# Sequence-model trunk: gated recurrence, spatial gating, attention and feed-forward layers

A Trainium2 kernel in Tile, and a series of changes to it. Each change is traced through the code, then its result is given.

The activations stay in SBUF as `xT`, and every projection except the one in `forget` runs on the tensor engine as three F32R products of high and low halves that accumulate in `pm` PSUM banks. Much of the vector and scalar work is written as Python generators; each `tick()` resumes every generator in `flight` once, in list order, and admits new ones up to `depth[0]`. In `mixer_ab`, `hgrn` handles one recurrence head: diagonal products into `dg`, seven levels of scaled copies in `E`, level products into `within` and `xps`, and an output product `op` that reads `st`, `s128`, `s1` and a value tile `itok`. Heads start at least `PACE` steps apart and share two `px` banks and a few rotating SBUF tags. The framework turns the order of reads and writes in the code into semaphores, and `add_manual_dep` adds ordering edges such as those of `held` and `tied`.

## The inputs

The reference program's inputs, by name, type and shape:

~~~text
x: float32 [1, 256, 2048]
mix_norm: float32 [2, 2048]
ab_w_in: float32 [1, 2048, 6144]
ab_sp_w: float32 [1, 8, 128, 128]
ab_sp_b: float32 [1, 8, 128]
ab_v_norm: float32 [1, 1024]
hgrn_gamma: float32 [3, 1024]
hgrn_o_norm: float32 [1, 128]
ab_w_out: float32 [1, 2048, 2048]
c_w_in: float32 [1, 2048, 8208]
c_b_f: float32 [1, 16]
c_q_norm: float32 [1, 128]
c_k_norm: float32 [1, 128]
c_w_out: float32 [1, 2048, 2048]
ffn_norm: float32 [2, 2048]
ffn_w_up: float32 [2, 2048, 11264]
ffn_conv_w: float32 [2, 3, 11264]
ffn_conv_b: float32 [2, 11264]
ffn_w_down: float32 [2, 5632, 2048]
~~~

## The kernel

This version passes the check below. Parts that the changes do not touch are left out, as marked.

~~~python
import math
from contextlib import ExitStack
import concourse.bass as bass
import concourse.tile as tile
from concourse import mybir
from concourse._compat import with_exitstack
F32 = mybir.dt.float32
F32R = mybir.dt.float32r
U16 = mybir.dt.uint16
AF = mybir.ActivationFunctionType
ALU = mybir.AluOpType
AX = mybir.AxisListType
P = 128
S = 256
D = 2048
KT = D // P
NH = 8
CH = 16
HID = 5632
HT = HID // P
STEPS = ((3, 1), (3, 1), (3, 2), (2, 0))
BLK = 32
LAG = 6
LOW = 64
WAIT = 4
PACE = 4
EPS = 1e-6
WARM = 8
FETCH = {0: (0, 1), 1: (1, 1), 2: (2, 2), 4: (4, 2), 6: (6, 2), 8: (8, 2), 10: (10, 2), 12: (12, 2), 14: (14, 2)}
LANE = 64
SMALL = 4
LEVELS = (64, 32, 16, 8, 4, 2, 1)
NL = len(LEVELS)
MCOLS = 2 * (NL + 1) * P
C_MIX, C_FFN, C_GAM = 0, 32, 64
C_ON, C_VN, C_QN, C_KN, C_BF = 88, 89, 97, 98, 99
C_CW = 100
C_CB = C_CW + 2 * 3 * 2 * HT
NPP = C_CB + 2 * 2 * HT
K_ID, K_TRI, K_CM, K_REV = 0, 128, 256, 384
NK = K_REV + P
LNEXP = "natural_log_exp_and_others"
TABLE = {AF.Ln: LNEXP, AF.Exp: LNEXP, AF.Sigmoid: "sigmoid_and_others",
         AF.Gelu: "gelu_and_others", AF.Silu: "silu_and_others"}
@with_exitstack
def tile_trunk(ctx: ExitStack, tc: tile.TileContext, x, pp_d, cst_d, mlev_d, msk_d,
               w_v, w_f, w_g, w_i, w_q, w_u, w_abo, w_cf, w_cqkv, w_cg, w_co, w_up, w_dn, spw_d, spb_d, out):
    nc = tc.nc
    V, SC, PE = nc.vector, nc.scalar, nc.tensor
    cp = ctx.enter_context(tc.tile_pool(name="cp", bufs=1))
    wp = ctx.enter_context(tc.tile_pool(name="wp", bufs=4))
    apool = ctx.enter_context(tc.tile_pool(name="ap", bufs=KT))
    tp = ctx.enter_context(tc.tile_pool(name="tp", bufs=2))
    pm = ctx.enter_context(tc.tile_pool(name="pm", bufs=4, space=bass.MemoryType.PSUM))
    count = [0]
    def nm(base):
        count[0] += 1
        return f"{base}_{count[0]}"
    xT = []
    xload = []
    for c0, n in ((0, 1), (1, 1), (2, 2), (4, 2), (6, 2), (8, 4), (12, 4)):
        t = cp.tile([P, n, S], F32, tag=f"x{c0}", name=f"x{c0}")
# ... lines 63 to 65 left out
    pp = cp.tile([P, -(-NPP // LANE) * LANE], F32, tag="pp", name="pp")
    cst = cp.tile([P, NK], F32, tag="cst", name="cst")
    ones = cp.tile([P, P], F32, tag="ones", name="ones")
    one1 = cp.tile([P, LANE], F32, tag="one1", name="one1")[:, 0:1]
# ... lines 70 to 75 left out
    def act(out_, in_, func, **kw):
        name = TABLE.get(func)
        if name is not None and name != epoch["set"]:
            ld = SC.preload_act_table_set(name)
            for o in epoch["ops"]:
                tc.add_manual_dep(ld.ins, o.ins.name, order, reason="table order")
            epoch.update(set=name, load=ld, ops=[ld])
        r = SC.activation(out_, in_, func, **kw)
        if name is not None:
            tc.add_manual_dep(r.ins, epoch["load"].ins.name, order, reason="table order")
            epoch["ops"].append(r)
        return r
    def view(ap, off, *dims):
        return bass.AP(ap.tensor, ap.offset + off, [list(ap.ap[0])] + [list(d) for d in dims])
    def back(ap):
        return view(ap, P - 1, (-1, P))
    def turned(ap):
        return view(ap, 0, (1, 2), (2, P))
    def bank():
        return psum["pool"].tile([P, 512], F32, tag="px", name=nm("px"), bufs=psum["banks"])
    def banks(stack, n):
        psum.update(pool=stack.enter_context(tc.tile_pool(name=nm("px"), bufs=1, space=bass.MemoryType.PSUM)), banks=n)
        return psum["pool"]
# ... lines 99 to 101 left out
    def tick():
        steps[0] += 1
        while queue and len(flight) < depth[0]:
            flight.append(queue.pop(0))
        for g in list(flight):
            if next(g, flight) is flight:
                flight.remove(g)
    depth = [2]
    def start(g):
        if next(g, g) is not g:
            flight.append(g)
    warm = pm.tile([P, 512], F32, tag="pm", name="warm")
    for i in range(WARM):
        PE.matmul(warm[:, 0:P], ones, ones, start=True, stop=True)
    def drain():
        while flight or queue:
            tick()
    deep = {"pool": None, "turn": 0, "dma": None}
    def in_turn(r):
        if deep["dma"] is not None:
            tc.add_manual_dep(r.ins, deep["dma"].ins.name, order, reason="queue order")
        deep["dma"] = r
    def fetch_x(k):
        if k in FETCH:
            c0, n = FETCH[k]
            t, i, _ = part[c0]
            in_turn(nc.sync.dma_start(t[:, i:i + n], x[:, c0:c0 + n, :]))
    def three(n):
        deep["turn"] += 1
        if deep["pool"] is not None and deep["turn"] > 12 and deep["turn"] % 2:
            pool, nw, ns = deep["pool"], 2, 2
        else:
            pool, nw, ns = wp, 4, 3
        w = pool.tile([P, n], F32, tag="w", name=nm("w"), bufs=nw)
        wh = pool.tile([P, n], F32R, tag="wh", name=nm("wh"), bufs=ns)
        wl = pool.tile([P, n], F32R, tag="wl", name=nm("wl"), bufs=ns)
        return w, wh, wl
    def halves(w, wh, wl):
        r = deep["wh"] = SC.activation(wh, w, AF.Copy)
        deep["wl"] = V.tensor_tensor(wl, w, wh.bitcast(F32), ALU.subtract)
        return r
    def weights(src, n, rows=None):
        w, wh, wl = three(n)
        nc.sync.dma_start(w if rows is None else w.rearrange("p (m c) -> p m c", m=rows), src)
        halves(w, wh, wl)
        return wh, wl
    def project_first(wsrc, norm, then):
        ps = [[pm.tile([P, 512], F32, tag="pm", name=nm("pm")) for _ in range(2)] for _ in range(2)]
        def piece(k, c, g, wh, wl, ks, T):
            for i in ks:
                a = norm.a[k + i]
                for j, (o, t) in enumerate(((0, wh), (0, wl), (S, wh))):
                    PE.matmul(ps[g][T], a[:, o + T * P:o + (T + 1) * P], t[:, i * 512:(i + 1) * 512],
                              start=k + i + j == 0, stop=k + i == KT - 1 and j == 2)
# ... lines 156 to 188 left out
        for g in range(2):
            for k in range(KT // 2, KT, 2):
                if g == 0:
                    fetch_x(k)
                    for i in range(2):
                        norm.feed_split(k + i)
                if "hold" in deep:
                    tick()
                w, wh, wl = three(1024)
                in_turn(nc.sync.dma_start(w, wsrc[g][:, k * 512:(k + 2) * 512]))
                r = halves(w, wh, wl)
                if "hold" not in deep:
                    deep["hold"] = r
                    then()
                for T in range(2):
                    piece(k, 2, g, wh, wl, range(2), T)
            yield ps[g]
        deep["dma"] = None
    def project(wsrc, acts, chunks=(8, 8), k0=0, run=2, narrow=False):
        ps = pm.tile([P, 512], F32, tag="pm", name=nm("pm"))
        nk = sum(chunks)
        done = 0
        for c in chunks:
# ... lines 212 to 214 left out
            for k1 in range(0, c, run):
# ... lines 216 to 223 left out
                for k in ks:
                    PE.matmul(ps, wh[:, k * P:(k + 1) * P], acts[done + k],
                              start=done + k == 0, stop=False, skip_group_check=True)
                for k in ks:
                    deep["last"] = PE.matmul(ps[:, S:2 * S], wl[:, k * P:(k + 1) * P], acts[done + k][:, 0:S],
                                             start=False, stop=done + k == nk - 1, skip_group_check=True)
            done += c
        return ps
    def project_tok(wsrc, norm, room=None):
        ps = [pm.tile([P, 512], F32, tag="pm", name=nm("pm")) for _ in range(2)]
        for k in range(0, KT, 2):
            tick()
            wh, wl = weights(wsrc[:, k * 512:(k + 2) * 512], 1024)
            if room is not None:
                ar = room()
                for i in range(2):
                    nc.gpsimd.tensor_copy(ar[:, i * S:(i + 1) * S].rearrange("p (u n) -> p u n", u=2),
                                          view(norm.a[k + i], S - 1, (S, 2), (-1, P)))
            for T in range(2):
                for i in range(2):
                    a = norm.a[k + i]
                    ah, al = a[:, T * P:(T + 1) * P], a[:, S + T * P:S + (T + 1) * P]
                    if T and room is not None:
                        ah, al = ar[:, i * S:i * S + P], ar[:, i * S + P:(i + 1) * S]
                    h, l = (t[:, i * 512:(i + 1) * 512] for t in (wh, wl))
                    PE.matmul(ps[T], ah, h, start=k + i == 0, stop=False)
                    PE.matmul(ps[T], ah, l, start=False, stop=False)
                    deep["last"] = PE.matmul(ps[T], al, h, start=False, stop=k + i == KT - 1)
        return ps
    def project_four(w4, acts, n, k0=0, ks=None, ps=None, more=False):
        begun = ps is not None
        ps = ps or [pm.tile([P, 512], F32, tag="pm", name=nm("pm")) for _ in range(2)]
        ks = ks or range(0, n, 2)
        for k in ks:
# ... lines 258 to 260 left out
            for T in range(2):
                for i in range(2):
                    a = acts(k + i) if callable(acts) else acts[k + i]
                    ah, al = a[:, T * P:(T + 1) * P], a[:, S + T * P:S + (T + 1) * P]
                    h, l = (view(t, i * P, (2 * P, 4), (1, P)) for t in (wh, wl))
                    PE.matmul(ps[T], ah, h, start=not begun and k + i == ks[0], stop=False)
                    PE.matmul(ps[T], ah, l, start=False, stop=False)
                    deep["mm"] = deep["last"] = PE.matmul(ps[T], al, h, start=False,
                                                          stop=not more and k + i == ks[-1] + 1)
        return ps
    def transposed(src, tmp, dst, queues=(nc.sync, nc.gpsimd)):
        for T in range(2):
            V.transpose(tmp.rearrange("p (b m i t) -> p b m i t", b=4, m=4, t=2)[:, :, :, :, T],
                        src(T).rearrange("p (m b j) -> p b m j", m=4, b=4))
        n = 2 * BLK
        for a in range(4):
            for b in range(4):
                queues[(a + b) % len(queues)].dma_start(dst[BLK * b:BLK * (b + 1), :, a * n:(a + 1) * n],
                                  tmp[BLK * a:BLK * (a + 1), b * 4 * n:(b + 1) * 4 * n]
                                  .rearrange("p (m r) -> p m r", m=4))
    def fold(ps):
        t = tp.tile([P, S], F32, tag="ev", name=nm("ev"), bufs=3)
        SC.activation(t, ps[:, S:2 * S], AF.Copy)
        V.tensor_tensor(t, ps[:, 0:S], t, ALU.add)
        return t
    def project_norm(wsrc, acts, R, out=None, run=2):
        t = fold(project(wsrc, acts, run=run))
        if out is None:
            out = t
        V.tensor_tensor(out, t, R, ALU.mult)
        return out
# ... lines 292 to 310 left out
    def held(r, last="wh"):
        tc.add_manual_dep(r.ins, deep[last].ins.name, order, reason="not before")
    def split_pairs(dst, src, gain=None):
        src = view(src, 0, (2, 2), (1, 2), (4, P // 2))
        h, lo = (dst[:, i * S:(i + 1) * S].rearrange("p (t u n) -> p t u n", t=2, u=2) for i in range(2))
        r = SC.activation(h, src, AF.Copy, scale=1.0 if gain is None else gain)
        if gain is None:
            V.tensor_tensor(lo, src, h.bitcast(F32), ALU.subtract)
        else:
            for t in range(2):
                V.scalar_tensor_tensor(lo[:, t], src[:, t], gain, h[:, t].bitcast(F32), ALU.mult, ALU.subtract)
        return r
    def rsq(dst, src, n):
        tag = "sq" if dst.shape[-1] == S else "rm"
        cols = dst.shape[-1] if dst.shape[-1] == S else LANE // math.prod(dst.shape[1:-1])
        m, t = (tp.tile(list(dst.shape[:-1]) + [max(cols, dst.shape[-1])], F32, tag=tag, name=nm(n_))
                [..., 0:dst.shape[-1]] for n_ in ("rm", "rt"))
        V.tensor_scalar(m, src, 1.0 / n, EPS, ALU.mult, ALU.add)
        act(dst, m, AF.Ln)
        act(dst, dst, AF.Exp, scale=-0.5)
        V.scalar_tensor_tensor(t, dst, -0.5, dst, ALU.mult, ALU.mult)
        V.tensor_tensor(t, t, m, ALU.mult)
        V.scalar_tensor_tensor(dst, t, 1.5, dst, ALU.add, ALU.mult)
    def sumsq(dst, src, sq):
        V.tensor_tensor(sq, src, src, ALU.mult)
        V.tensor_reduce(dst, sq.rearrange("p (h d) -> p h d", d=P), AX.X, ALU.add)
    class Norm:
        def __init__(self, col, turn=False):
            self.col = col
            self.turn = turn
            self.Rt = None
            self.a = [None] * KT
            self.acc = cp.tile([P, S], F32, tag="acc", name=nm("acc"), bufs=2)
            self.n = 0
        def feed_split(self, k, eng=SC):
            a = apool.tile([P, 512], F32R, tag="a", name=nm("a"), bufs=KT)
            split(a, xT[k], pp[:, self.col + k:self.col + k + 1], eng, self.turn)
            self.a[k] = a
        def feed_square(self, k, eng=None):
            if self.n == 0:
                r = SC.activation(self.acc, xT[k], AF.Square)
            else:
                sq = tp.tile([P, S], F32, tag="sq", name=nm("sq"))
                r = SC.activation(sq, xT[k], AF.Square)
            if "mm" not in deep:
                tc.add_manual_dep(r.ins, deep["hold"].ins.name, order, reason="not before")
            if self.n:
                (eng or V).tensor_tensor(self.acc, self.acc, sq, ALU.add)
            self.n += 1
        def feed(self, k):
            self.feed_split(k)
            self.feed_square(k)
        def finish_tok(self):
            p2 = bank()
            for T in range(2):
                lhs = self.acc[:, T * P:(T + 1) * P] if not self.turn else view(self.acc, T, (2, P))
                r = PE.matmul(p2[:, 2 * T:2 * T + 2], lhs, ones[:, 0:2], start=True, stop=True)
                if "mm" in deep:
                    tc.add_manual_dep(r.ins, deep["mm"].ins.name, order, reason="not before")
            Rt = cp.tile([P, LANE], F32, tag="Rt", name=nm("Rt"), bufs=2)[:, 0:2]
            yield
            yield
            rsq(Rt, p2[:, 0:4].rearrange("p (t two) -> p t two", two=2)[:, :, 0], D)
            self.Rt = Rt
        def finish(self, tok=False):
            ps = bank()
            PE.matmul(ps[:, 0:S], ones, self.acc, start=True, stop=True)
            R = cp.tile([P, S], F32, tag="R", name=nm("R"), bufs=2)
            rsq(R, ps[:, 0:S], D)
            if not tok:
                return R
            for _ in self.finish_tok():
                pass
            return R, self.Rt
    def add_x(m, ps):
        t = tp.tile([P, S], F32, tag="ev", name=nm("ev"), bufs=3)
        SC.activation(t, ps[:, S:2 * S], AF.Copy)
        V.tensor_tensor(xT[m], xT[m], ps[:, 0:S], ALU.add)
        V.tensor_tensor(xT[m], xT[m], t, ALU.add)
# ... lines 390 to 407 left out
    def mixer_ab(norm):
        es = ExitStack()
        hp = es.enter_context(tc.tile_pool(name="hp", bufs=1))
        px = banks(es, 2)
        def quad(n):
            return hp.tile([P, 512], F32R, tag="two", name=nm(n), bufs=2 * NH)
        def keep(n):
            return hp.tile([P, S], F32, tag="mg" if n == "mg" else "lf", name=nm(n), bufs=NH)
        gv, late = [], []
        def finish():
            for k in range(KT):
                norm.feed_square(k)
                if k % 2:
                    yield
            late.extend(norm.finish(tok=True))
        for g, ps in enumerate(project_first(w_v, norm, lambda: queue.append(finish()))):
            v = hp.tile([P, 2, 512], F32, tag="tok", name=nm("gv"), bufs=2)
            gv.append(v)
            if g == 0:
                SC.activation(v[:, 0], ps[0], AF.Copy)
                SC.activation(v[:, 1], ps[1], AF.Copy)
            else:
                drain()
                R, Rt = late
                last = ps
        A = norm.a
        def fetch_late(*args):
            r = SC.dma_start(*args)
            tc.add_manual_dep(r.ins, deep["hold"].ins.name, order, reason="queue order")
        fetch_late(cst, cst_d)
        fetch_late(pp[:, C_FFN:C_CW], pp_d[:, C_FFN:C_CW])
        def wide(n):
            return hp.tile([P, 1024], F32, tag="QK", name=nm(n), bufs=2)
        wt = [wide("wt").rearrange("p (h c) -> p h c", h=NH) for _ in range(2)]
        fetch_late(wt[0], spw_d)
        fetch_late(wt[1], spb_d.partition_broadcast(P))
        fetch_late(pp[:, C_CW:NPP], pp_d[:, C_CW:NPP])
        msk = hp.tile([P, NL * P], U16, tag="msk", name="msk")
        kst = hp.tile([P, NL * P], F32, tag="smk", name="kst", bufs=1)
        fetch_late(kst, msk_d)
        V.tensor_copy(msk, kst)
        V.tensor_tensor(wt[0], wt[0], cst[:, K_TRI:K_TRI + P].unsqueeze(1)
                        .to_broadcast([P, NH, P]), ALU.mult)
        mg = [keep("mg") for _ in range(NH)]
        def mix(h):
            ps = bank()
            for c in range(2):
                d0 = (h % 4) * P
                PE.matmul(ps[:, c * P:(c + 1) * P], gv[h // 4][:, c, d0:d0 + P], wt[0][:, h],
                          start=True, stop=True)
            V.scalar_tensor_tensor(mg[h].rearrange("p (c t) -> p c t", c=2),
                                   ps[:, 0:S].rearrange("p (c t) -> p c t", c=2),
                                   pp[:, C_VN + h:C_VN + h + 1],
                                   wt[1][:, h].unsqueeze(1).to_broadcast([P, 2, P]),
                                   ALU.mult, ALU.add)
        ss = hp.tile([P, LANE], F32, tag="ss", name="ss")
        def mixes():
            for g in (1, 0):
                yield
                for T in range(2):
                    held(act(gv[g][:, T], last[T] if g else gv[0][:, T], AF.Gelu, scale=Rt[:, T:T + 1]))
            for g in (1, 0):
                for T in range(2):
                    i = (2 * g + T) * 4
                    j = hp.tile([P, 512], F32, tag="smk", name=nm("junk"), bufs=1)
                    held(V.tensor_tensor(j, gv[g][:, T], gv[g][:, T], ALU.mult), "wl")
                    V.tensor_reduce(ss[:, i:i + 4], j.rearrange("p (h d) -> p h d", d=P), AX.X, ALU.add)
                    yield
            yield
            rsq(ss[:, 0:2 * NH], ss[:, 0:2 * NH], P)
            bound()
            for g in range(2):
                yield
                for T in range(2):
                    i = (2 * g + T) * 4
                    v4 = gv[g][:, T].rearrange("p (h d) -> p h d", d=P)
                    held(V.tensor_tensor(v4, v4, ss[:, i:i + 4].unsqueeze(2).to_broadcast([P, 4, P]),
                                         ALU.mult), "wl")
            yield
            yield
            for h in range(NH):
                mix(h)
                yield
        ps = bank()
        PE.matmul(ps[:, 0:2], cst[:, K_REV:K_REV + P], Rt, start=True, stop=True)
        Rr = hp.tile([P, LANE], F32, tag="Rr", name="Rr")[:, 0:2]
        V.tensor_copy(Rr[:, 0:1], Rt[:, 0:1])
        V.tensor_copy(Rr[:, 1:2], ps[:, 1:2])
        gam = pp[:, C_GAM:C_GAM + 3 * NH]
        gm = hp.tile([P, LANE], F32, tag="gm", name="gm")
        mx, sm_, lb, omlb = (gm[:, i * NH:(i + 1) * NH] for i in range(4))
        ge = gm[:, 4 * NH:7 * NH]
        g3 = [gam[:, i * NH:(i + 1) * NH] for i in range(3)]
        e3 = [ge[:, i * NH:(i + 1) * NH] for i in range(3)]
        def bound():
            V.tensor_tensor(mx, g3[0], g3[1], ALU.max)
            V.tensor_tensor(mx, mx, g3[2], ALU.max)
            for i in range(3):
                V.tensor_tensor(e3[i], g3[i], mx, ALU.subtract)
            act(ge, ge, AF.Exp)
            V.tensor_tensor(omlb, e3[1], e3[2], ALU.add)
            V.tensor_tensor(sm_, omlb, e3[0], ALU.add)
            V.reciprocal(sm_, sm_)
            V.tensor_tensor(omlb, omlb, sm_, ALU.mult)
            V.tensor_tensor(lb, e3[0], sm_, ALU.mult)
            V.tensor_scalar(lb, lb, 2.0 ** -63, None, ALU.max)
        queue.append(mixes())
        lf, kq = [], []
        def gates(j, z):
            for _ in range(LAG):
                yield
            for i in range(4):
                l = keep("lf")
                t = hp.tile([P, 4, P], F32, tag="two", name=nm("kq"), bufs=2 * NH)
                first, second = view(z, i * S, (2, P)), view(z, (i + 1) * S - 1, (-2, P))
                held(act(l[:, 0:P], first, AF.Sigmoid))
                act(l[:, P:S], second, AF.Sigmoid)
                act(t[:, 0], first, AF.Sigmoid, scale=-1.0)
                act(t[:, 3], second, AF.Sigmoid, scale=-1.0)
                h = len(kq)
                ks = view(t, 0, (3 * P, 2), (1, P))
                V.tensor_scalar(ks, ks, omlb[:, h:h + 1], None, ALU.mult)
                lf.append(l)
                kq.append(t)
                yield
        for j in range(2):
            ps = project_four(w_f[4 * j:4 * j + 4], A, KT)
            z, tmp = (hp.tile([P, 1024], F32, tag="E", name=nm(n), bufs=2) for n in ("zf", "tmp"))
            for T in range(2):
                SC.activation(z[:, T * 512:(T + 1) * 512], ps[T], AF.Copy, scale=Rt[:, T:T + 1])
            t = hp.tile([P, 1024], F32, tag="o", name=nm("turn"), bufs=2)
            transposed(lambda T: z[:, T * 512:(T + 1) * 512], tmp, t.rearrange("p (m t) -> p m t", m=4))
            queue.append(gates(j, t))
        yB = [None] * KT
        depth[0] = 4
        itoks, left, os_ = [], [NH], []
        def tied(r):
            tc.add_manual_dep(r.ins, deep["last"].ins.name, order, reason="not before")
        H = P // 2
        sts = [hp.tile([P, 2, P], F32, tag=f"st{i}", name=f"st{i}") for i in range(3)]
        for st in sts:
            V.memset(st[H:P, 0, 0:H], 0.0)
            V.memset(st[0:H, 1, H:P], 0.0)
        within = [px.tile([P, 512], F32, tag=f"lv{i}", name=f"lv{i}") for i in range(2)]
        for w in within:
            V.memset(w, 0.0)
        first = [0]
        def hgrn(h):
            l, t = lf[h], kq[h]
            d0 = (h % 4) * P
            while steps[0] < first[0]:
                yield
            first[0] = steps[0] + PACE
            yield
            yield
            SC.activation(l, l, AF.Identity, bias=lb[:, h:h + 1], scale=omlb[:, h:h + 1])
            st = sts[h % 3]
            dg = bank()
            for T in range(2):
                for r in (0, H):
                    PE.matmul(dg[r:r + H, T * H:(T + 1) * H], t[:, 3 * T, r:r + H], t[:, 2 - T, r:r + H],
                              start=True, stop=True)
            for r in (0, H):
                V.tensor_tensor(st[r:r + H, :, r:r + H], dg[r:r + H, 0:P].rearrange("p (a b) -> p a b", a=2),
                                ident[r:r + H, r:r + H].unsqueeze(1).to_broadcast([H, 2, H]), ALU.mult)
            yield
            V.tensor_tensor(t[:, 1:3], t[:, 1:3], view(l, P, (-P, 2), (1, P)), ALU.mult)
            E = hp.tile([P, NL, 2, P], F32, tag="E", name=nm("E"), bufs=2)
            tot = l
            tots = hp.tile([P, S], F32, tag="tot", name=nm("tot"), bufs=1)
            for li in reversed(range(NL)):
                n = LEVELS[li]
                m = P // n
                for sl in range(2):
                    two = P + n if sl else 3 * P + n
                    SC.activation(E[:, li, sl].rearrange("p (b two n) -> p b two n", two=2, n=n),
                                  view(t, P * sl, (2 * n, 64 // n), (two, 2), (1, n)), AF.Copy)
                if li:
                    both = view(t, 0, (2 * P + n, 2), (2 * n, P // n), (1, n))
                    V.tensor_tensor(both, both, view(tot, 1, (-1, 2), (2, m), (0, n)), ALU.mult)
                    nt = tots[:, S - 2 * m:S - m]
                    V.tensor_tensor(nt, view(tot, 0, (2, m)), view(tot, 1, (2, m)), ALU.mult)
# ... lines 590 to 592 left out
                    V.tensor_tensor(even, even, view(tot, 1, (m, 2), (0, n)), ALU.mult)
                if n in (4, 16):
                    yield
            for _ in range(4):
                yield
            for li in reversed(range(1, NL)):
                d = within[(li - 1) // 4]
                for r in (0, H):
                    c = (li - 1) % 4 * P + r
                    tied(PE.matmul(d[r:r + H, c:c + H], E[:, li, 0, r:r + H], E[:, li, 1, r:r + H],
                                   start=True, stop=True))
            xps = bank()
            for r in (0, H):
                tied(PE.matmul(xps[r:r + H, P:P + H], E[:, 0, 0, r:r + H], E[:, 0, 1, H - r:P - r],
                               start=True, stop=True))
            tied(PE.matmul(xps[:, 0:P], t[:, 0], t[:, 1], start=True, stop=True))
            s128 = hp.tile([P, P], F32, tag="s128", name=nm("s128"), bufs=3)
            SC.activation(back(s128), xps[:, 0:P], AF.Copy)
            for r in (0, H):
                SC.activation(st[r:r + H, r // H, H - r:P - r], xps[r:r + H, P:P + H], AF.Copy)
            for li in reversed(range(1, NL)):
                n = LEVELS[li]
                c = (li - 1) % 4 * P
                sv = view(st[:, 1], 0, (2 * n, 64 // n), (n - P, 2), (1, n))
                V.copy_predicated(sv, *(t_.rearrange("p (b two n) -> p b two n", two=2, n=n)
                                        for t_ in (msk[:, li * P:(li + 1) * P], within[(li - 1) // 4][:, c:c + P])))
            s1 = hp.tile([P, P], F32, tag="s1", name=nm("s1"), bufs=2)
            SC.activation(back(s1), st[:, 1], AF.Copy)
            yield
            yield
            yield
            while len(itoks) <= h // 4 or steps[0] < itoks[h // 4][1] + 2:
                yield
            itok = itoks[h // 4][0]
            op = bank()
            i0, i1 = (itok[:, T, d0:d0 + P] for T in range(2))
            tied(PE.matmul(op[:, 0:P], st[:, 0], i0, start=True, stop=True))
            tied(PE.matmul(op[:, P:S], s128, i0, start=True, stop=False))
            tied(PE.matmul(op[:, P:S], s1, i1, start=False, stop=True))
            so = hp.tile([P, LANE], F32, tag="so", name=nm("so"), bufs=2)[:, 0:2]
            ot = hp.tile([P, P], F32, tag="ot", name=nm("ot"), bufs=1)
# ... lines 634 to 637 left out
            for T in range(2):
                SC.activation(os_[h // 4][:, T, d0:d0 + P], op[:, T * P:(T + 1) * P], AF.Copy,
                              scale=so[:, T:T + 1])
            left[0] -= 1
        gz = []
        def values(j):
            ps = project_tok(w_i[j], norm, lambda: hp.tile([P, 512], F32R, tag="ar", name=nm("ar"), bufs=2))
            itok = hp.tile([P, 2, 512], F32, tag="tok", name=nm("itok"), bufs=2)
            for T in range(2):
                SC.activation(itok[:, T], ps[T], AF.Copy, scale=Rr[:, T:T + 1])
            itoks.append((itok, steps[0]))
        silu = []
        def gated(j):
            while left[0] > NH - 4 * (j + 1):
                yield
            z, t = gz[j], os_[j].rearrange("p t c -> p (t c)")
            while len(silu) < j:
                yield
            yield
# ... lines 657 to 661 left out
            transposed(lambda T: z[:, T], hp.tile([P, 1024], F32, tag="tok", name=nm("tmp"), bufs=2),
# ... lines 663 to 669 left out
                held(split_pairs(y, t[:, i * S:(i + 1) * S], pp[:, C_ON:C_ON + 1]))
                yield
        for h in range(NH):
            if h in (3, 6):
                values(h // 4)
            while len(kq) <= h:
                tick()
            if h % 4 == 0:
                os_.append(hp.tile([P, 2, 512], F32, tag="o", name=nm("o"), bufs=2))
# ... lines 679 to 688 left out
        def spatial(j, z):
            for _ in range(LAG):
                yield
            for i in range(4):
                b = 4 * j + i
                u = keep("zu")
                held(act(u.rearrange("p (t n) -> p t n", t=2), view(z, i * S, (1, 2), (2, P)), AF.Gelu))
                V.tensor_tensor(u, u, mg[b], ALU.mult)
                yB[b] = quad("ya")
                split(yB[b], u, turn=True)
                yield
        for j in range(2):
            ps = project_four(w_u[4 * j:4 * j + 4], A, KT)
            z, tmp = (hp.tile([P, 1024], F32, tag="E", name=nm(n), bufs=2) for n in ("zu", "tmp"))
            for T in range(2):
                SC.activation(z[:, T * 512:(T + 1) * 512], ps[T], AF.Copy, scale=Rt[:, T:T + 1])
            t = hp.tile([P, 1024], F32, tag="tok", name=nm("turn"), bufs=2)
            transposed(lambda T: z[:, T * 512:(T + 1) * 512], tmp, t.rearrange("p (m t) -> p m t", m=4))
            depth[0] = 4
            queue.append(spatial(j, t))
        nxt = Norm(C_FFN, turn=True)
        def product(k):
            n = (k + 8) % KT
            while yB[n] is None:
                tick()
            return yB[n]
        def stretch(q, ks, **kw):
            return project_four(w_abo[4 * q:4 * q + 4], product, KT, ks=ks, **kw)
        ahead = None
        for q in range(4):
            if q == 0:
                ps = stretch(0, (0, 2, 4, 6, 8, 10), more=True)
                ahead = stretch(1, (0, 2, 4, 6), more=True)
                stretch(0, (12, 14), ps=ps)
            elif q == 1:
# ... lines 724 to 726 left out
            z = hp.tile([P, 2, 512], F32, tag="tok", name=nm("zo"), bufs=2)
            tmp = hp.tile([P, 1024], F32, tag="E", name=nm("tmp"), bufs=2)
            dst = wide("dst").rearrange("p (m t) -> p m t", m=4)
            if q == 0:
                depth[0] = 2
            add_four(q, ps, z, tmp, dst, nxt)
        es.close()
        banks(ctx, 4)
        return nxt
    def mixer_c(norm):
        es = ExitStack()
        hp = es.enter_context(tc.tile_pool(name="cpool", bufs=1))
        dp = es.enter_context(tc.tile_pool(name="dp", bufs=1, space=bass.MemoryType.DRAM))
        A = norm.a
        early = project_tok(w_cqkv[0], norm), project_tok(w_cqkv[CH // 4], norm)
        drain()
        depth[0] = 2
        R, Rt = norm.finish(), norm.Rt
        yB = []
        gq = hp.tile([P, LANE], F32, tag="gq", name="gq")[:, 0:1]
        V.tensor_scalar(gq, pp[:, C_QN:C_QN + 1], float(P) ** -0.5, None, ALU.mult)
        ct = hp.tile([P, 2, 2 * CH], F32, tag="ct", name="ct")[..., 0:CH]
        cb = hp.tile([P, CH * S], F32, tag="big", name="cb").rearrange("p (h s) -> p h s", s=S)
        def forget():
            w2 = hp.tile([P, KT, LOW + CH], F32R, tag="w2", name="w2")
            V.memset(w2.bitcast(F32), 0.0)
            ps = pm.tile([P, 512], F32, tag="pm", name=nm("pm"))
            for k0 in range(0, KT, 8):
                tick()
                w = wp.tile([P, 1024], F32, tag="w", name=nm("w"), bufs=4)
# ... lines 757 to 763 left out
            t = hp.tile([CH, 512], F32, tag="f2", name="f2")
            SC.activation(t, ps[LOW:LOW + CH], AF.Copy)
            V.tensor_tensor(t, ps[0:CH], t, ALU.add)
            f, fa, on = (hp.tile([CH, S], F32, tag=n, name=n) for n in ("f", "fa", "on"))
            fc = hp.tile([P, S], F32, tag="fc", name="fc")
# ... lines 769 to 778 left out
            cd = dp.tile([CH, S], F32, tag="cd", name="cd")
            nc.gpsimd.dma_start(cd, fc[0:CH, :])
            return fc, cd
        def spread(g):
            c4 = slice(4 * g, 4 * g + 4)
            nc.gpsimd.dma_start(cb[:, c4], cd[c4].partition_broadcast(P))
        def columns(fc):
            ps = bank()
            for T in range(2):
                PE.transpose(ps[:, T * P:(T + 1) * P], fc[:, T * P:(T + 1) * P], ident)
            V.tensor_copy(ct, ps[:, 0:S].rearrange("p (t c) -> p t c", t=2)[..., 0:CH])
        left = [CH]
        os_ = []
        def attend(h, q, k, v, o):
            d0 = (h % 4) * P
            qk = hp.tile([P, 2, S], F32, tag="qk", name=nm("qk"), bufs=2)
            for j, (t, g) in enumerate(((q, gq), (k, pp[:, C_KN:C_KN + 1]))):
# ... lines 796 to 798 left out
            yield
            sp = bank()
            PE.matmul(sp[:, 0:P], qk[:, 0, 0:P], qk[:, 1, 0:P], start=True, stop=True)
            PE.matmul(sp[:, P:3 * P], qk[:, 0, P:S], qk[:, 1], start=True, stop=True)
            sc = hp.tile([P, 3, P], F32, tag="sc", name=nm("sc"), bufs=3)
            scf = sc.rearrange("p a b -> p (a b)")
# ... lines 805 to 810 left out
            mxs = hp.tile([P, LANE], F32, tag="mxs", name=nm("mxs"), bufs=2)[:, 0:2]
            sms = hp.tile([P, LANE], F32, tag="sms", name=nm("sms"), bufs=4)[:, 0:2]
            parts = ((0, P), (P, 3 * P))
            for T, (a, b) in enumerate(parts):
                V.tensor_reduce(mxs[:, T:T + 1], scf[:, a:b], AX.X, ALU.max, negate=True)
            for T, (a, b) in enumerate(parts):
                last = act(scf[:, a:b], scf[:, a:b], AF.Exp, bias=mxs[:, T:T + 1],
                           accum_out=sms[:, T:T + 1])
            V.reciprocal(sms, sms)
            yield
            yield
            pps = bank()
            for b in range(3):
                r = PE.transpose(pps[:, b * P:(b + 1) * P], sc[:, b], ident)
                tc.add_manual_dep(r.ins, last.ins.name, order, reason="in a row")
            pt = hp.tile([P, 3 * P], F32, tag="pt", name=nm("pt"), bufs=2)
            SC.activation(pt, pps[:, 0:3 * P], AF.Copy)
            yield
            op = bank()
            v0, v1 = (v[:, T, d0:d0 + P] for T in range(2))
            PE.matmul(op[:, 0:P], pt[:, 0:P], v0, start=True, stop=True)
            PE.matmul(op[:, P:S], pt[:, P:S], v0, start=True, stop=False)
            PE.matmul(op[:, P:S], pt[:, S:3 * P], v1, start=False, stop=True)
            for T in range(2):
                SC.activation(o[:, T, d0:d0 + P], op[:, T * P:(T + 1) * P], AF.Copy, scale=sms[:, T:T + 1])
            left[0] -= 1
        def piece(tag, bufs):
            return hp.tile([P, 1024], F32, tag=tag, name=nm(tag), bufs=bufs).rearrange("p (t c) -> p t c", t=2)
        def flat(t):
            return t.rearrange("p t c -> p (t c)")
        def heads(t):
            return flat(t).rearrange("p (m t) -> p m t", m=4)
        for g in range(CH // 4):
            qkv = []
            ss = hp.tile([P, 2, 2, LANE // 4], F32, tag="ss", name=nm("ss"), bufs=2)[..., 0:4]
            for j in range(3):
# ... lines 847 to 852 left out
                for T in range(2):
                    SC.activation(z[:, T], ps[T], AF.Copy, scale=Rt[:, T:T + 1])
                    if j < 2:
                        s = hp.tile([P, 512], F32, tag="junk", name=nm("junk"), bufs=1)
# ... lines 857 to 872 left out
        def gate(q, z):
# ... lines 874 to 882 left out
            for i in range(4):
                if not room:
                    tag, n = ("big", 8) if not yB else ("o", 2)
                    w = hp.tile([P, n * 512], F32R, tag=tag, name=nm("yc"), bufs=1 if n > 2 else CH // 4)
                    room.extend(w[:, c * 512:(c + 1) * 512] for c in range(n))
# ... lines 888 to 891 left out
        for q in range(CH // 4):
# ... lines 893 to 896 left out
            queue.append(gate(q, z))
        nxt = Norm(C_FFN + KT, turn=True)
        for q in range(4):
            ps = project_four(w_co[4 * q:4 * q + 4], yB, KT)
# ... lines 901 to 903 left out
    def ffn(l, norm, last):
        es = ExitStack()
        hp = es.enter_context(tc.tile_pool(name="fp", bufs=1))
        deep.update(pool=es.enter_context(tc.tile_pool(name="fw", bufs=1)), turn=0)
        A = norm.a
        depth[0] = 4
        nxt = None if last else Norm(C_MIX + KT)
        def room():
            return (hp.tile([P, 1024], F32, tag="tmp", name=nm("tmp"), bufs=1),
                    hp.tile([P, 4, S], F32, tag="zt", name=nm("zt"), bufs=2))
        def four(j0):
            ps = project_four(w_up[l, j0:j0 + 4], A, KT)
            tmp, zt = room()
            def empty():
                while norm.Rt is None:
                    yield
                z = [hp.tile([P, 512], F32, tag="z", name=nm("z"), bufs=2) for _ in range(2)]
                for T in range(2):
                    SC.activation(z[T], ps[T], AF.Copy, scale=norm.Rt[:, T:T + 1])
                transposed(lambda T: z[T], tmp, zt)
                for _ in range(LAG):
                    yield
            return zt, empty()
        def conv(z, j, half):
            def w(i):
                c = C_CW + (l * 3 + i) * 2 * HT + j
                return pp[:, c:c + 1]
            cb = C_CB + l * 2 * HT + j
            c = hp.tile([P, S], F32, tag="conv", name=nm("conv"), bufs=6)
            held(SC.activation(c, z, AF.Identity, bias=pp[:, cb:cb + 1], scale=w(2)))
            V.scalar_tensor_tensor(c[:, 1:], z[:, :S - 1], w(1), c[:, 1:], ALU.mult, ALU.add)
            V.scalar_tensor_tensor(c[:, 2:], z[:, :S - 2], w(0), c[:, 2:], ALU.mult, ALU.add)
            return c
        def up(j0):
            za, ea = four(j0)
            ca = []
            def gate():
                yield from ea
                for i in range(4):
                    a = conv(za[:, i], j0 + i, 0)
                    act(a, a, AF.Silu)
                    ca.append(a)
                    yield
            start(gate())
            zb, eb = four(HT + j0)
            def fill():
                yield from eb
                for i in range(4):
                    b = conv(zb[:, i], HT + j0 + i, 1)
                    V.tensor_tensor(b, b, ca[i], ALU.mult)
                    t = hp.tile([P, 512], F32R, tag="hid", name=nm("hid"), bufs=20)
                    split(t, b, turn=True)
                    hid.append(t)
                    yield
            start(fill())
        y = hp.tile([P, 2, D], F32, tag="y", name=nm("y"))
        def add_y(q, finish):
            tmp, zt = room()
            near = last and q == 2
            transposed(lambda T: y[:, T, q * 512:(q + 1) * 512], tmp, zt,
                       (nc.sync, nc.gpsimd, SC) if near else (nc.sync, nc.gpsimd))
            def rest():
                for _ in range(3 if near else LAG - 2 * (q == 3)):
                    yield
                for i in range(4):
                    m = 4 * q + i
                    held(V.tensor_tensor(xT[m], xT[m], zt[:, i], ALU.add), "wl")
                    if finish:
                        finish_x(m)
                    if not near and (q < 3 or i % 2):
                        yield
                if q == 3 and not last:
                    for _ in range(WAIT):
                        yield
                    yield from nxt.finish_tok()
            queue.append(rest())
        def finish_x(m):
            if last:
                t, i, end = part[m]
                if m >= KT - 4:
                    nc.sync.dma_start(out[:, m, :], xT[m])
                elif m == end:
                    nc.sync.dma_start(out[:, m - i:m + 1, :], t)
            else:
                nxt.feed(m)
        def down(k0, hid, first, final):
            n = len(hid)
            for q in range(4):
                if last and final and q == 3:
                    for m in range(4 * q, KT):
# ... lines 994 to 996 left out
                        if not end:
                            t = tp.tile([P, S], F32, tag="ev", name=nm("ev"), bufs=3)
# ... lines 999 to 1054 left out
def kernel(**inputs):
# ... lines 1056 to 1060 left out
    def cols(v):
        return np.ascontiguousarray(v.reshape(-1, P).T)
    def blocks(w, n=P):
        k, m = w.shape
        return np.ascontiguousarray(
            w.reshape(k // P, P, m // n, n).transpose(2, 1, 0, 3)).reshape(m // n, P, k // P * n)
# ... lines 1067 to 1074 left out
    def ab(part):
        c = "uvqfig".index(part) * (D // 2)
        return a["ab_w_in"][0][:, c:c + D // 2]
# ... lines 1078 to 1095 left out
    for name, v in arrays.items():
        v = np.ascontiguousarray(v)
        feed[f"in_{name}"] = v
        args.append(nc.dram_tensor(f"in_{name}", v.shape, F32, kind="ExternalInput").ap())
    args.append(nc.dram_tensor("out", (P, KT, S), F32, kind="ExternalOutput").ap())
# ... lines 1101 to 1105 left out
~~~

## The check

Each version is built for the chip and then run in the instruction-level simulator with its race detector on. The run must end, and the outputs must be finite and agree with the reference within bounds. A version can fail by a data race (a PSUM bank conflict among them), a semaphore race, a deadlock, NaN or inf, wrong values, a read of memory that it has not written, or a refusal by the build. The simulator fills memory that was never written with NaN and refuses most reads of bytes that still belong to an earlier tile. Tile gives a tile its slot at its first write; tiles of one tag take their slots in the order in which the code first writes them, while other ready work may be reordered; a deadlock over slots is found when the kernel is built.

## Change 1, to the kernel above

~~~diff
--- before.py
+++ after.py
@@ -443,14 +443,13 @@
         fetch_late(wt[1], spb_d.partition_broadcast(P))
         fetch_late(pp[:, C_CW:NPP], pp_d[:, C_CW:NPP])
         msk = hp.tile([P, NL * P], U16, tag="msk", name="msk")
-        kst = hp.tile([P, NL * P], F32, tag="smk", name="kst", bufs=1)
+        kst = hp.tile([P, NL, 2, P], F32, tag="E", name="kst", bufs=2).rearrange("p a b c -> p (a b c)")[:, 0:NL * P]
         fetch_late(kst, msk_d)
         V.tensor_copy(msk, kst)
         V.tensor_tensor(wt[0], wt[0], cst[:, K_TRI:K_TRI + P].unsqueeze(1)
                         .to_broadcast([P, NH, P]), ALU.mult)
         mg = [keep("mg") for _ in range(NH)]
-        def mix(h):
-            ps = bank()
+        def mix(h, ps):
             for c in range(2):
                 d0 = (h % 4) * P
                 PE.matmul(ps[:, c * P:(c + 1) * P], gv[h // 4][:, c, d0:d0 + P], wt[0][:, h],
@@ -469,7 +468,7 @@
             for g in (1, 0):
                 for T in range(2):
                     i = (2 * g + T) * 4
-                    j = hp.tile([P, 512], F32, tag="smk", name=nm("junk"), bufs=1)
+                    j = hp.tile([P, 512], F32, tag="junk", name=nm("junk"), bufs=1)
                     held(V.tensor_tensor(j, gv[g][:, T], gv[g][:, T], ALU.mult), "wl")
                     V.tensor_reduce(ss[:, i:i + 4], j.rearrange("p (h d) -> p h d", d=P), AX.X, ALU.add)
                     yield
@@ -485,8 +484,10 @@
                                          ALU.mult), "wl")
             yield
             yield
-            for h in range(NH):
-                mix(h)
+            for h in range(0, NH, 2):
+                ps = bank()
+                mix(h, ps[:, 0:S])
+                mix(h + 1, ps[:, S:2 * S])
                 yield
         ps = bank()
         PE.matmul(ps[:, 0:2], cst[:, K_REV:K_REV + P], Rt, start=True, stop=True)
@@ -539,12 +540,13 @@
             transposed(lambda T: z[:, T * 512:(T + 1) * 512], tmp, t.rearrange("p (m t) -> p m t", m=4))
             queue.append(gates(j, t))
         yB = [None] * KT
-        depth[0] = 4
+        depth[0] = 5
         itoks, left, os_ = [], [NH], []
         def tied(r):
             tc.add_manual_dep(r.ins, deep["last"].ins.name, order, reason="not before")
+            return r
         H = P // 2
-        sts = [hp.tile([P, 2, P], F32, tag=f"st{i}", name=f"st{i}") for i in range(3)]
+        sts = [hp.tile([P, 2, P], F32, tag=f"st{i}", name=f"st{i}") for i in range(4)]
         for st in sts:
             V.memset(st[H:P, 0, 0:H], 0.0)
             V.memset(st[0:H, 1, H:P], 0.0)
@@ -561,12 +563,12 @@
             yield
             yield
             SC.activation(l, l, AF.Identity, bias=lb[:, h:h + 1], scale=omlb[:, h:h + 1])
-            st = sts[h % 3]
+            st = sts[h % 4]
             dg = bank()
             for T in range(2):
                 for r in (0, H):
-                    PE.matmul(dg[r:r + H, T * H:(T + 1) * H], t[:, 3 * T, r:r + H], t[:, 2 - T, r:r + H],
-                              start=True, stop=True)
+                    tied(PE.matmul(dg[r:r + H, T * H:(T + 1) * H], t[:, 3 * T, r:r + H], t[:, 2 - T, r:r + H],
+                                   start=True, stop=True))
             for r in (0, H):
                 V.tensor_tensor(st[r:r + H, :, r:r + H], dg[r:r + H, 0:P].rearrange("p (a b) -> p a b", a=2),
                                 ident[r:r + H, r:r + H].unsqueeze(1).to_broadcast([H, 2, H]), ALU.mult)
@@ -618,9 +620,8 @@
                                         for t_ in (msk[:, li * P:(li + 1) * P], within[(li - 1) // 4][:, c:c + P])))
             s1 = hp.tile([P, P], F32, tag="s1", name=nm("s1"), bufs=2)
             SC.activation(back(s1), st[:, 1], AF.Copy)
-            yield
-            yield
-            yield
+            for _ in range(5):
+                yield
             while len(itoks) <= h // 4 or steps[0] < itoks[h // 4][1] + 2:
                 yield
             itok = itoks[h // 4][0]
@@ -670,8 +671,8 @@
                 held(split_pairs(y, t[:, i * S:(i + 1) * S], pp[:, C_ON:C_ON + 1]))
                 yield
         for h in range(NH):
-            if h in (3, 6):
-                values(h // 4)
+            if h in (4, 7):
+                values(len(itoks))
             while len(kq) <= h:
                 tick()
             if h % 4 == 0:
~~~

The change moves `kst` to tag `E`, pairs heads per bank in `mix`, uses four `sts`, ties the `dg` matmuls, raises `depth` to 5, and delays the output step of `hgrn` and the `values` calls. Two things are to be checked: whether each head's reads of `s1` and `s128` are issued before a later head needs those slots, and whether `kst` leaves its `E` slot before later tiles need it.

Starts of `hgrn` lie at least `PACE`, four steps, apart. A head started at step s passes 2+1+2+4 yields, writes `s128` and `s1` at s+9, and reads both in `op` at s+14 or two steps after its `itok` is appended. At that pace head h+2 writes the two-slot `s1` at s+17 and head h+3 the three-slot `s128` at s+21, both later. If the `itok` wait is longer, `op` still needs only its head's own tiles, `itok`, a `px` bank and, through `tied`, a projection matmul traced earlier. A waiting `s1` copy holds no bank and a waiting `s128` copy holds one of two, so `op` runs and frees the slot. `sts[h % 4]` is rewritten at s+18 or later, and iteration 4 calls `values` before head 4, so that write also follows the wait.

`kst` is filled by one DMA and read once, by `V.tensor_copy(msk, kst)`. All later mask reads use `msk`, so the `E` slot is free for `zf` and `tmp`. In `mix` each `start=True` matmul has its own columns and nothing accumulates.

Verdict: it passes the check.

Result: the version passed the check.

## Change 2, on top of change 1

~~~diff
--- before.py
+++ after.py
@@ -449,11 +449,15 @@
         V.tensor_tensor(wt[0], wt[0], cst[:, K_TRI:K_TRI + P].unsqueeze(1)
                         .to_broadcast([P, NH, P]), ALU.mult)
         mg = [keep("mg") for _ in range(NH)]
+        def tied(r):
+            tc.add_manual_dep(r.ins, deep["last"].ins.name, order, reason="not before")
+            return r
         def mix(h, ps):
             for c in range(2):
                 d0 = (h % 4) * P
-                PE.matmul(ps[:, c * P:(c + 1) * P], gv[h // 4][:, c, d0:d0 + P], wt[0][:, h],
-                          start=True, stop=True)
+                tied(PE.matmul(ps[:, c * P:(c + 1) * P], gv[h // 4][:, c, d0:d0 + P], wt[0][:, h],
+                               start=True, stop=True))
+            yield
             V.scalar_tensor_tensor(mg[h].rearrange("p (c t) -> p c t", c=2),
                                    ps[:, 0:S].rearrange("p (c t) -> p c t", c=2),
                                    pp[:, C_VN + h:C_VN + h + 1],
@@ -486,8 +490,11 @@
             yield
             for h in range(0, NH, 2):
                 ps = bank()
-                mix(h, ps[:, 0:S])
-                mix(h + 1, ps[:, S:2 * S])
+                both = [mix(h + i, ps[:, i * S:(i + 1) * S]) for i in range(2)]
+                for m in both:
+                    next(m)
+                for m in both:
+                    next(m, None)
                 yield
         ps = bank()
         PE.matmul(ps[:, 0:2], cst[:, K_REV:K_REV + P], Rt, start=True, stop=True)
@@ -542,9 +549,6 @@
         yB = [None] * KT
         depth[0] = 5
         itoks, left, os_ = [], [NH], []
-        def tied(r):
-            tc.add_manual_dep(r.ins, deep["last"].ins.name, order, reason="not before")
-            return r
         H = P // 2
         sts = [hp.tile([P, 2, P], F32, tag=f"st{i}", name=f"st{i}") for i in range(4)]
         for st in sts:
@@ -595,19 +599,17 @@
                     V.tensor_tensor(even, even, view(tot, 1, (m, 2), (0, n)), ALU.mult)
                 if n in (4, 16):
                     yield
-            for _ in range(4):
-                yield
-            for li in reversed(range(1, NL)):
-                d = within[(li - 1) // 4]
+            for _ in range(5):
+                yield
+            xps = bank()
+            tied(PE.matmul(xps[:, 0:P], t[:, 0], t[:, 1], start=True, stop=True))
+            for li in reversed(range(NL)):
+                d = within[(li - 1) // 4] if li else xps
                 for r in (0, H):
-                    c = (li - 1) % 4 * P + r
-                    tied(PE.matmul(d[r:r + H, c:c + H], E[:, li, 0, r:r + H], E[:, li, 1, r:r + H],
-                                   start=True, stop=True))
-            xps = bank()
-            for r in (0, H):
-                tied(PE.matmul(xps[r:r + H, P:P + H], E[:, 0, 0, r:r + H], E[:, 0, 1, H - r:P - r],
-                               start=True, stop=True))
-            tied(PE.matmul(xps[:, 0:P], t[:, 0], t[:, 1], start=True, stop=True))
+                    o = r if li else H - r
+                    c = (li - 1) % 4 * P + r if li else P
+                    deep["last"] = tied(PE.matmul(d[r:r + H, c:c + H], E[:, li, 0, r:r + H], E[:, li, 1, o:o + H],
+                                                  start=True, stop=True))
             s128 = hp.tile([P, P], F32, tag="s128", name=nm("s128"), bufs=3)
             SC.activation(back(s128), xps[:, 0:P], AF.Copy)
             for r in (0, H):
~~~

The change splits `mix` into tied matmuls and a later evacuation, and in `hgrn` adds a yield, issues the `xps` product first, and stores each level matmul in `deep["last"]`. Two things are to be checked: whether each head's reads of `E` are issued before the head two later takes that slot, and whether the new `deep["last"]` edges and the `px` bank order form no cycle.

`E` is first written at step s+3 of a head started at s. The yields 2+1+2+5 put the level loop at s+10, where all fourteen matmuls that read `E`, twelve into `within` and two into `xps`, are traced in one resumption. `PACE = 4` makes the head two later start at s+8 or after, so it first writes that slot at s+11, after the reads.

`tied` looks up `deep["last"]` before the new matmul is stored there, so every edge points to a matmul already traced. In `mixes` both `next` passes run in one resumption, so the four matmuls and two evacuations of a bank finish in the code before another `bank()`. The readers of `dg` and `xps` also follow in the same resumption.

An `s1` or `s128` slot can point forward only when `itok` is late: a later head's copy then waits for an earlier head's `op`. A waiting `s1` copy holds no `px` bank and a waiting `s128` copy holds one, `op` takes the other, and the level matmuls need only `t`, `E`, `within`, `xps` and matmuls traced earlier. The chain therefore has no circle.

Verdict: it passes the check.

Result: the version passed the check.

## Change 3, on top of change 2

~~~diff
--- before.py
+++ after.py
@@ -567,7 +567,7 @@
             yield
             yield
             SC.activation(l, l, AF.Identity, bias=lb[:, h:h + 1], scale=omlb[:, h:h + 1])
-            st = sts[h % 4]
+            st = sts[h % 3]
             dg = bank()
             for T in range(2):
                 for r in (0, H):
~~~

The change makes `hgrn` rotate through three of the four `sts` tiles, with the five yields before the level matmuls and five after `s1` unchanged. Two things are to be checked: whether the `op` matmul of head `h` reads `st[:, 0]` before head `h + 3` overwrites it, given `PACE`, and whether every `st` block a head reads was written by that head or zeroed.

A head started at step s writes its diagonal blocks two steps later, with `V.tensor_tensor(st[r:r + H, :, r:r + H], ...)`. One yield, two in the level loop, five before the level matmuls and five after `s1` bring it to s+15, where `op` reads `st[:, 0]`. `PACE = 4` lets head h+3 start at s+12, and it writes the same tile, since `h % 3` repeats, at s+14. Where head 3's start is set by its place in the loop instead, it still writes two steps after starting. Head 0 waits for `itoks[0]`, which `values` appends in iteration 4 after eight more ticks, and then for two steps. The write of head 3 thus stands before the read of head 0 in the code, and the framework enforces exactly that order, so no race exists.

The `dg` and `xps` lines never write `st[H:P, 0, 0:H]`, and in the passing version heads 4 to 7 also reuse their tiles without a new `V.memset`, so the zeros there are not the fault. The diagonal blocks are: head 0's `op` multiplies `i0` by head 3's entries. The outputs are finite and wrong.

Verdict: it gives wrong values.

Result: the version gave wrong values.

~~~text
output 0 (1, 256, 2048): relative error 6.552e-01 (under 2e-2 is asked for); farthest at (0, 8, 1906): -26.528409957885742 for 14.156381607055664
~~~

## Change 4, on top of change 2

~~~diff
--- before.py
+++ after.py
@@ -449,15 +449,11 @@
         V.tensor_tensor(wt[0], wt[0], cst[:, K_TRI:K_TRI + P].unsqueeze(1)
                         .to_broadcast([P, NH, P]), ALU.mult)
         mg = [keep("mg") for _ in range(NH)]
-        def tied(r):
-            tc.add_manual_dep(r.ins, deep["last"].ins.name, order, reason="not before")
-            return r
         def mix(h, ps):
             for c in range(2):
                 d0 = (h % 4) * P
-                tied(PE.matmul(ps[:, c * P:(c + 1) * P], gv[h // 4][:, c, d0:d0 + P], wt[0][:, h],
-                               start=True, stop=True))
-            yield
+                PE.matmul(ps[:, c * P:(c + 1) * P], gv[h // 4][:, c, d0:d0 + P], wt[0][:, h],
+                          start=True, stop=True)
             V.scalar_tensor_tensor(mg[h].rearrange("p (c t) -> p c t", c=2),
                                    ps[:, 0:S].rearrange("p (c t) -> p c t", c=2),
                                    pp[:, C_VN + h:C_VN + h + 1],
@@ -490,11 +486,8 @@
             yield
             for h in range(0, NH, 2):
                 ps = bank()
-                both = [mix(h + i, ps[:, i * S:(i + 1) * S]) for i in range(2)]
-                for m in both:
-                    next(m)
-                for m in both:
-                    next(m, None)
+                mix(h, ps[:, 0:S])
+                mix(h + 1, ps[:, S:2 * S])
                 yield
         ps = bank()
         PE.matmul(ps[:, 0:2], cst[:, K_REV:K_REV + P], Rt, start=True, stop=True)
@@ -549,6 +542,9 @@
         yB = [None] * KT
         depth[0] = 5
         itoks, left, os_ = [], [NH], []
+        def tied(r):
+            tc.add_manual_dep(r.ins, deep["last"].ins.name, order, reason="not before")
+            return r
         H = P // 2
         sts = [hp.tile([P, 2, P], F32, tag=f"st{i}", name=f"st{i}") for i in range(4)]
         for st in sts:
~~~

The change returns `mix` to a plain function with untied matmuls and immediate evacuation, and moves `tied` back below the gates, keeping the new `hgrn` level order. Two things are to be checked: whether untied `mix` matmuls can be scheduled around the tied ones without a cycle over the `px` banks, and whether both heads' halves of a shared bank keep their data until read.

The operands of the `mix` matmuls are `gv[h // 4]` and `wt[0]`, both finished by earlier code, and their only slot is the `px` bank taken just before. Their readers are the two `V.scalar_tensor_tensor` calls, which write `mg[h]` from an eight-slot tag with one tile per head. Both calls stand before the next `yield`, so no other generator asks for a bank in between. Releasing the bank therefore waits for nothing of `hgrn`. The tied matmuls depend on matmuls already traced, and `tied` is defined before any head runs. No bank waits for one that comes after it, apart from an `xps` whose `s128` copy awaits an earlier `op`, and that `op` uses the second bank.

`mix(h, ps[:, 0:S])` fills columns 0 to 255 and `mix(h + 1, ps[:, S:2 * S])` columns 256 to 511. The Trainium skill's page "PSUM — Partial Sum Buffer" states that `first_mm` clears written-bits over the bank, not data. Each region gets one matmul and never accumulates, so both halves survive. Same-bank accesses by PE and VectorE are serialized by the framework.

Verdict: it passes the check.

Result: the version passed the check.

## Change 5, on top of change 2

~~~diff
--- before.py
+++ after.py
@@ -449,15 +449,11 @@
         V.tensor_tensor(wt[0], wt[0], cst[:, K_TRI:K_TRI + P].unsqueeze(1)
                         .to_broadcast([P, NH, P]), ALU.mult)
         mg = [keep("mg") for _ in range(NH)]
-        def tied(r):
-            tc.add_manual_dep(r.ins, deep["last"].ins.name, order, reason="not before")
-            return r
         def mix(h, ps):
             for c in range(2):
                 d0 = (h % 4) * P
-                tied(PE.matmul(ps[:, c * P:(c + 1) * P], gv[h // 4][:, c, d0:d0 + P], wt[0][:, h],
-                               start=True, stop=True))
-            yield
+                PE.matmul(ps[:, c * P:(c + 1) * P], gv[h // 4][:, c, d0:d0 + P], wt[0][:, h],
+                          start=True, stop=True)
             V.scalar_tensor_tensor(mg[h].rearrange("p (c t) -> p c t", c=2),
                                    ps[:, 0:S].rearrange("p (c t) -> p c t", c=2),
                                    pp[:, C_VN + h:C_VN + h + 1],
@@ -490,11 +486,8 @@
             yield
             for h in range(0, NH, 2):
                 ps = bank()
-                both = [mix(h + i, ps[:, i * S:(i + 1) * S]) for i in range(2)]
-                for m in both:
-                    next(m)
-                for m in both:
-                    next(m, None)
+                mix(h, ps[:, 0:S])
+                mix(h + 1, ps[:, S:2 * S])
                 yield
         ps = bank()
         PE.matmul(ps[:, 0:2], cst[:, K_REV:K_REV + P], Rt, start=True, stop=True)
@@ -549,6 +542,9 @@
         yB = [None] * KT
         depth[0] = 5
         itoks, left, os_ = [], [NH], []
+        def tied(r):
+            tc.add_manual_dep(r.ins, deep["last"].ins.name, order, reason="not before")
+            return r
         H = P // 2
         sts = [hp.tile([P, 2, P], F32, tag=f"st{i}", name=f"st{i}") for i in range(4)]
         for st in sts:
@@ -622,8 +618,9 @@
                                         for t_ in (msk[:, li * P:(li + 1) * P], within[(li - 1) // 4][:, c:c + P])))
             s1 = hp.tile([P, P], F32, tag="s1", name=nm("s1"), bufs=2)
             SC.activation(back(s1), st[:, 1], AF.Copy)
-            for _ in range(5):
-                yield
+            yield
+            yield
+            yield
             while len(itoks) <= h // 4 or steps[0] < itoks[h // 4][1] + 2:
                 yield
             itok = itoks[h // 4][0]
@@ -673,8 +670,8 @@
                 held(split_pairs(y, t[:, i * S:(i + 1) * S], pp[:, C_ON:C_ON + 1]))
                 yield
         for h in range(NH):
-            if h in (4, 7):
-                values(len(itoks))
+            if h in (3, 6):
+                values(h // 4)
             while len(kq) <= h:
                 tick()
             if h % 4 == 0:
~~~

The change unties `mix`, shortens the wait after `s1` from five yields to three, and calls `values` at heads 3 and 6 again. Two things are to be checked: whether all reads of the earlier `tok` tiles are issued before `itok` needs their slots, and whether untied `mix` matmuls and the `deep["last"]` chain in `hgrn` can be ordered without a cycle over `px` banks.

The `tok` tag has two slots, held by `gv[0]` and `gv[1]`, whose last readers are in `mixes`. That generator traces `mix(6)` and `mix(7)` on its fifteenth resumption: eleven yields precede the first pair, and each pair adds one. `gates(0)` is queued after `mixes`, and its third `kq` entry appears on its ninth resumption, after `LAG = 6` yields. Iteration 2 does not pass `while len(kq) <= h` before that, so `mixes` has had at least nine. `values(0)` in iteration 3 adds eight ticks before it writes `itok`, seventeen in all. Every `gv` read is traced by then. Indices 3 // 4 and 6 // 4 select `w_i[0]` and `w_i[1]` in order.

The `mix` matmuls need finished `gv` and `wt[0]`, and their bank is read within the same resumption, so it never waits for `hgrn`. Each `deep["last"]` edge points to an earlier matmul. A head now reads `st`, `s128` and `s1` at s+13, or two steps after its `itok` is appended if that is later, while their next writers come at s+18, s+22 and s+18 or later. If `itok` is late, heads 3 and 4 are queued after `itoks[0]` is appended, so their writes of `s128` and `st` still follow head 0's reads, and an `s1` copy that waits for an `op` holds no bank.

Verdict: it passes the check.

Result: the version passed the check.

## Change 6, on top of change 1

~~~diff
--- before.py
+++ after.py
@@ -449,11 +449,15 @@
         V.tensor_tensor(wt[0], wt[0], cst[:, K_TRI:K_TRI + P].unsqueeze(1)
                         .to_broadcast([P, NH, P]), ALU.mult)
         mg = [keep("mg") for _ in range(NH)]
+        def tied(r):
+            tc.add_manual_dep(r.ins, deep["last"].ins.name, order, reason="not before")
+            return r
         def mix(h, ps):
             for c in range(2):
                 d0 = (h % 4) * P
-                PE.matmul(ps[:, c * P:(c + 1) * P], gv[h // 4][:, c, d0:d0 + P], wt[0][:, h],
-                          start=True, stop=True)
+                tied(PE.matmul(ps[:, c * P:(c + 1) * P], gv[h // 4][:, c, d0:d0 + P], wt[0][:, h],
+                               start=True, stop=True))
+            yield
             V.scalar_tensor_tensor(mg[h].rearrange("p (c t) -> p c t", c=2),
                                    ps[:, 0:S].rearrange("p (c t) -> p c t", c=2),
                                    pp[:, C_VN + h:C_VN + h + 1],
@@ -486,8 +490,11 @@
             yield
             for h in range(0, NH, 2):
                 ps = bank()
-                mix(h, ps[:, 0:S])
-                mix(h + 1, ps[:, S:2 * S])
+                both = [mix(h + i, ps[:, i * S:(i + 1) * S]) for i in range(2)]
+                for m in both:
+                    next(m)
+                for m in both:
+                    next(m, None)
                 yield
         ps = bank()
         PE.matmul(ps[:, 0:2], cst[:, K_REV:K_REV + P], Rt, start=True, stop=True)
@@ -542,9 +549,6 @@
         yB = [None] * KT
         depth[0] = 5
         itoks, left, os_ = [], [NH], []
-        def tied(r):
-            tc.add_manual_dep(r.ins, deep["last"].ins.name, order, reason="not before")
-            return r
         H = P // 2
         sts = [hp.tile([P, 2, P], F32, tag=f"st{i}", name=f"st{i}") for i in range(4)]
         for st in sts:
~~~

The change defines `tied` earlier, ties the `mix` matmuls to `deep["last"]`, and issues both heads' matmuls before either evacuation into `mg`. Two things are to be checked: whether `deep["last"]` is set, and adds no cycle, whenever `mix` runs, and whether the two `next` passes complete both generators with each half of the shared bank intact when read.

`queue.append(mixes())` stands before the `project_four` calls on `w_f`, and every pass over k there stores `deep["last"]`. `mixes` yields eleven times before it first reaches `mix`, on its twelfth resumption, so the key is present. `tied` is now defined above `mix` and returns its argument. Each edge points from a new matmul to one already traced. That earlier matmul belongs to a projection, which accumulates in the `pm` banks and needs nothing from this `mix` or its `px` bank, so the edge closes no circle.

The list `both` binds `h + i` and its half of `ps` when it is built. The first `next` on each generator issues two matmuls, four in all, at columns 0, 128, 256 and 384 of one 512-column bank. The second `next`, with default `None`, runs `V.scalar_tensor_tensor` and ends the generator. The Trainium skill's page "PSUM — Partial Sum Buffer" says that a starting matmul clears bits over the bank and leaves the data outside its own output alone. No region is accumulated, so each half is intact when it is read. No tick occurs between matmuls and reads.

Verdict: it passes the check.

Result: the version passed the check.
